# A change to a kernel

A Trainium2 kernel in Tile for eight cores. Each change is traced through the code before it is run; then its result is given, and at the end why.

## The inputs

From the reference program:

~~~python
D_MODEL = 1024
BATCH = 1
SEQ = 512
DEPTH = 1
N_HEADS_A = D_MODEL // 128
HEAD_DIM_A = 64
A_QK_WIDTH = N_HEADS_A * 2 * HEAD_DIM_A
A_V_WIDTH = N_HEADS_A * 2 * HEAD_DIM_A
N_HEADS_B = D_MODEL // 128
DK_B = 128
DV_B = 128
B_QK_WIDTH = N_HEADS_B * DK_B
B_V_WIDTH = N_HEADS_B * DV_B
CONV_B = 4
CHUNK_B = 64
N_BRANCH = 2
D_FF = ((8 * D_MODEL // 3 + 127) // 128) * 128
CONV_FF = 3
D_PLE = 256
N_BUCKETS = 32
MAX_DISTANCE = 128
Q_BLOCK = 128
EPS = 1e-6
NEG_INF = -1e30
SPLITS = (A_QK_WIDTH, A_QK_WIDTH, A_V_WIDTH, B_QK_WIDTH, B_QK_WIDTH, B_V_WIDTH, B_V_WIDTH, N_HEADS_B, N_HEADS_B, N_BRANCH * D_MODEL)
D_IN = sum(SPLITS)
kernel_name = "hybrid_diffattn_gdn_convffn_block"
~~~

The reference program's inputs, by name, type and shape, before any split over the cores:

~~~text
x: bfloat16 [1, 512, 1024]
p: bfloat16 [1, 1, 512, 256]
w_in: bfloat16 [1, 1024, 9232]
attn_norm: bfloat16 [1, 1024]
qnorm_a: bfloat16 [1, 64]
knorm_a: bfloat16 [1, 64]
lam_a: bfloat16 [1, 4, 64]
subln_a: bfloat16 [1, 128]
rel_bias: bfloat16 [32, 8]
conv_b: bfloat16 [1, 4, 3072]
a_log_b: bfloat16 [1, 8]
dt_bias_b: bfloat16 [1, 8]
onorm_b: bfloat16 [1, 128]
w_br_a: bfloat16 [1, 1024, 1024]
w_br_b: bfloat16 [1, 1024, 1024]
w_out: bfloat16 [1, 1024, 1024]
ffn_norm: bfloat16 [1, 1024]
w_up: bfloat16 [1, 1024, 5632]
conv_ff: bfloat16 [1, 3, 5632]
conv_ff_bias: bfloat16 [1, 5632]
w_down: bfloat16 [1, 2816, 1024]
ple_norm: bfloat16 [1, 1024]
w_ple_gate: bfloat16 [1, 1024, 1024]
w_ple_proj: bfloat16 [1, 256, 1024]
~~~

## The kernel

This version passes the check below. Parts that the changes do not touch are left out, as marked.

~~~python
import contextlib
import numpy as np
import concourse.bass as bass
from concourse import mybir
F32 = mybir.dt.float32
F16 = mybir.dt.float16
BF = mybir.dt.bfloat16
AF = mybir.ActivationFunctionType
ALU = mybir.AluOpType
AX = mybir.AxisListType
GROUPS = [list(range(8))]
EPS = 1e-6
LAM_INIT = 0.2
FT = [(0, 128), (128, 128), (256, 96)]
LNEXP = "natural_log_exp_and_others"
def input_shard_spec():
    ax = ("core_a", "core_b", "hbm")
    return {"p": (None, None, ax, None), "w_down": (None, ax, None)}
def _rel_onehot():
    n = np.arange(-127, 513)
    nf = np.maximum(n, 1).astype(np.float32)
    large = 16 + (np.log(nf / np.float32(16)) / np.float32(np.log(8.0)) * np.float32(16)).astype(np.int32)
    b = np.where(n < 16, n, np.minimum(large, 31))
    oh = np.zeros((33, 640), np.float32)
    for c, (nn, bb) in enumerate(zip(n, b)):
        if nn < 0:
            oh[32, c] = -1e30
        else:
            oh[bb, c] = 1.0
    return oh[:, ::-1].copy()
def kernel(tc, ins, outs):
    nc = tc.nc
    V, S, G, SP = nc.vector, nc.scalar, nc.gpsimd, nc.sync
    w_in = ins["w_in"][0]
    pid = nc.partition_id()
# ... lines 36 to 47 left out
    oh_d = nc.inline_tensor(_rel_onehot(), name="oh_d")
    class Chain:
        on = False
        prev = None
        def _run(self, fn, a, k):
            m = fn(*a, **k)
            if self.on and self.prev is not None:
                after(m, self.prev)
            self.prev = m
            return m
        def matmul(self, *a, **k):
            return self._run(nc.tensor.matmul, a, k)
        def transpose(self, *a, **k):
            return self._run(nc.tensor.transpose, a, k)
    T = Chain()
    def after(later, earlier, sync=False):
        cls = mybir.DependencyClass.Sync if sync else mybir.DependencyClass.NoSync
        tc.add_manual_dep(later.ins, earlier.ins.name, mybir.DependencyInfo(cls, mybir.DependencyReason.DATA), reason="order")
    with contextlib.ExitStack() as es:
        const = es.enter_context(tc.sbuf_pool(name="const", bufs=1))
        wts = es.enter_context(tc.sbuf_pool(name="wts", bufs=1))
        mid = es.enter_context(tc.sbuf_pool(name="mid", bufs=1))
# ... lines 70 to 74 left out
        def PS(tag, name, dt=F32, cols=512):
            return ps.tile([128, cols], dt, tag=tag, bufs={"mm": 3, "tp": 1, "g": 4}[tag], name=name)
        def W(shape, dt, name, tag=None, bufs=None, pool=None):
            kw = {}
            if tag:
                kw["tag"] = tag
            if bufs:
                kw["bufs"] = bufs
            return (pool or cur[0]).tile(shape, dt, name=name, **kw)
        oh = const.tile([33, 640], BF, name="oh")
        G.dma_start(out=oh[:], in_=oh_d[:, :])
        rb = const.tile([33, 1], BF, name="rb")
        V.memset(rb[:], 1.0)
        xs = early.tile([128, 4, 1024], BF, name="xs", tag="xs", bufs=1)
        xsrc = ins["x"][0].rearrange("(i p) c -> p i c", p=128)
        ca = const.tile([128, 128], F16, name="ca")
        rows = const.tile([32, 128], BF, name="rows")
        V.memset(rows[:], 0.0)
        SP.dma_start(out=xs[:, 0, :], in_=xsrc[:, 0, :])
        S.dma_start(out=xs[:, 1, :], in_=xsrc[:, 1, :])
        SP.dma_start(out=xs[:, 2, :], in_=xsrc[:, 2, :])
        S.dma_start(out=xs[:, 3, :], in_=xsrc[:, 3, :])
        SP.dma_start(out=ca[:], in_=ca_d[:, :])
        S.dma_start(out=rows[0:8, :], in_=ins["attn_norm"][0].rearrange("(k c) -> k c", c=128))
        G.dma_start(out=rb[0:32, :], in_=ins["rel_bias"][:, bass.ds(pid, 1)], allow_slow_non_contiguous=True)
        rowsc = const.tile([32, 128], BF, name="rowsc")
        V.memset(rowsc[:], 0.0)
        cbr = ins["conv_b"][0].rearrange("j (s c) -> j s c", s=3)
        for s_ in (1, 0, 2):
            G.dma_start(out=rowsc[4 * s_:4 + 4 * s_, :], in_=cbr[:, s_, bass.ds(pid * 128, 128)])
        w_in_r = w_in.rearrange("(k p) c -> p k c", p=128)
        wblk = {}
        def load_wblk(nm, base):
            t = wsm.tile([128, 8, 128], BF, name="w_" + nm, tag="w_" + nm, bufs=1)
            SP.dma_start(out=t[:], in_=w_in_r[:, :, bass.ds(pid * 128 + base, 128)])
            wblk[nm] = t
        wba = early.tile([128, 8, 2], BF, name="wba")
        for j in range(2):
            SP.dma_start(out=wba[:, :, j:j + 1], in_=w_in_r[:, :, bass.ds(pid + (7168 + 8 * j), 1)], allow_slow_non_contiguous=True)
        load_wblk("k", 4096)
        ad = const.tile([128, 2], BF, name="ad")
        cb = const.tile([128, 3 * 128 + 8 * 64], F16, name="cb")
        SP.dma_start(out=cb[:], in_=cb_d[:, :])
        load_wblk("q", 3072)
        rows2 = const.tile([32, 128], BF, name="rows2")
        V.memset(rows2[:], 0.0)
        for r_, nm in ((0, "qnorm_a"), (1, "knorm_a")):
            for j in range(2):
                SP.dma_start(out=rows2[r_:r_ + 1, j * 64:(j + 1) * 64], in_=ins[nm][0:1, :])
        load_wblk("qa", 0)
        SP.dma_start(out=rows2[2:3, :], in_=ins["subln_a"][0:1, :])
        SP.dma_start(out=rows2[3:4, :], in_=ins["onorm_b"][0:1, :])
        load_wblk("ka", 1024)
        SP.dma_start(out=rows2[8:16, :], in_=ins["ffn_norm"][0].rearrange("(k c) -> k c", c=128))
        SP.dma_start(out=rows2[16:24, :], in_=ins["ple_norm"][0].rearrange("(k c) -> k c", c=128))
        load_wblk("v", 5120)
        lamb = const.tile([128, 4, 64], BF, name="lamb")
        SP.dma_start(out=lamb[:].rearrange("p a b -> p (a b)"), in_=ins["lam_a"].rearrange("o a b -> o (a b)").to_broadcast([128, 256]))
        cfr = const.tile([4, 2, 352], BF, name="cfr")
        cfsrc = ins["conv_ff"][0].rearrange("j (g c) -> j g c", g=2)
# ... lines 135 to 138 left out
        x_my = wts.tile([128, 512], BF, name="x_my")
        wgl = []
        def load_wgl(hh, **kw):
            t = early.tile([128, 2, 2048], BF, name="wgl%d" % hh, **kw)
            SP.dma_start(out=t[:], in_=w_in_r[:, 2 * hh:2 * hh + 2, 7184:9232])
            wgl.append(t)
        for hh in range(3):
            load_wgl(hh)
        def load_full(nm, kt=8, later=None, **kw):
            t = wts.tile([128, kt, 1024], BF, name="wf_" + nm, **(dict(kw, bufs=1) if kw else {}))
            src = ins[nm][0].rearrange("(k p) c -> p k c", p=128)
            for hh in range(kt // 2):
                d_ = SP.dma_start(out=t[:, 2 * hh:2 * hh + 2, :], in_=src[:, 2 * hh:2 * hh + 2, :])
                if later is not None:
                    after(d_, later, sync=True)
            return t
        wz = const.tile([128, 512], BF, name="wz")
        V.memset(wz[:], 0.0)
        def warm(n, first=None):
            pz_ = PS("tp", "warm")
            for q_ in range(n):
                m_ = T.matmul(pz_[:], lhsT=wz[:, 0:128], rhs=wz[:], start=True, stop=True)
                if q_ == 0 and first is not None:
                    after(m_, first)
            return m_
        w_last = warm(18)
        id16 = ca[:]
        um16, flip16, pair16 = (cb[:, k * 128:(k + 1) * 128] for k in range(3))
        st64, idc = cb[:, 384:448], cb[:, 448:512]
        lv64 = [cb[:, 512 + k * 64:576 + k * 64] for k in range(6)]
        epst = const.tile([128, 1], F32, name="epst")
        V.memset(epst[:], EPS)
        idb = const.tile([128, 128], BF, name="idb")
        V.tensor_copy(idb[:], id16)
        tpv = PS("tp", "tpv", BF, 32)
        T.transpose(tpv[:], rows[:], idb[0:32, 0:32])
        cols = const.tile([128, 8], F32, name="cols")
        g_attn = lambda k: cols[:, k:k + 1]
# ... lines 177 to 182 left out
        for i in range(4):
            if i % 2 == 0:
                S.activation(junk[:], xs[:, i, :], AF.Square, accum_out=ssx[:, i:i + 1])
            else:
                V.scalar_tensor_tensor(junkv[:], xs[:, i, :], 1.0, xs[:, i, :], ALU.mult, ALU.mult, accum_out=ssx[:, i:i + 1])
        S.activation(rsx[:], ssx[:], AF.Ln, bias=epst[:], scale=1.0 / 1024)
        rsx_done = S.activation(rsx[:], rsx[:], AF.Exp, scale=-0.5)
        for i in range(4):
            dg_last = V.tensor_scalar(dg[:, i, :], id16, rsx[:, i:i + 1], None, ALU.mult)
        after(V.tensor_copy(cols[:], tpv[:, 0:8]), dg_last)
        hT = wsm.tile([128, 8, 512], F16, name="hT", tag="hT", bufs=1)
        for k in range(8):
            pt = PS("g" if k < 4 else "mm" if k < 7 else "tp", "pt")
            for i in range(4):
                pt_m = T.matmul(pt[:, i * 128:(i + 1) * 128], lhsT=xs[:, i, k * 128:(k + 1) * 128], rhs=dg[:, i, :], start=True, stop=True)
            if k % 2:
                hT_act = S.activation(hT[:, k, :], pt[:], AF.Copy, scale=g_attn(k))
            else:
                hT_last = V.tensor_scalar(hT[:, k, :], pt[:], g_attn(k), None, ALU.mult)
        G.dma_start(out=ad[:, 0:1], in_=ins["a_log_b"][0:1, bass.ds(pid, 1)].to_broadcast([128, 1]))
        G.dma_start(out=ad[:, 1:2], in_=ins["dt_bias_b"][0:1, bass.ds(pid, 1)].to_broadcast([128, 1]))
        flipb = const.tile([128, 128], BF, name="flipb")
        G.tensor_copy(flipb[:], flip16)
        id32 = const.tile([128, 128], F32, name="id32")
        G.tensor_copy(id32[:], id16)
        mneg = const.tile([128, 128], F16, name="mneg")
        G.tensor_scalar(mneg[:], um16, -1.0, 30000.0, ALU.add, ALU.mult)
        um32 = const.tile([128, 128], F32, name="um32")
        G.tensor_copy(um32[:], um16)
        pair32 = const.tile([128, 128], F32, name="pair32")
        G.tensor_copy(pair32[:], pair16)
        ones32 = const.tile([128, 128], F32, name="ones32")
        G.memset(ones32[:], 1.0)
        ones_b = const.tile([128, 128], BF, name="ones_b")
        G.memset(ones_b[:], 1.0)
        half_b = const.tile([128, 128], BF, name="half_b")
        G.memset(half_b[:], 0.0)
        for j in range(2):
            G.memset(half_b[j * 64:(j + 1) * 64, j * 64:(j + 1) * 64], 1.0)
        tpc = PS("tp", "tpc", BF, 32)
        T.transpose(tpc[:], rowsc[:], idb[0:32, 0:32])
        colc = const.tile([128, 12], F32, name="colc")
        after(V.tensor_copy(colc[:], tpc[:, 0:12]), hT_last)
        dgc = W([128, 12, 128], F16, "dgc")
        for m in (4, 5, 6, 7):
            dgck = V.tensor_scalar(dgc[:, m, :], id16, colc[:, m:m + 1], None, ALU.mult)
        for m in (0, 1, 2, 3, 8, 9, 10, 11):
            dgc_last = G.tensor_scalar(dgc[:, m, :], id16, colc[:, m:m + 1], 1.0, ALU.mult, ALU.mult)
        load_wgl(3, tag="xs", bufs=1)
        wpp = load_full("w_ple_proj", 2)
        p_my = wts.tile([64, 256], BF, name="p_my")
        SP.dma_start(out=p_my[:], in_=ins["p"][0, 0])
        wbra = load_full("w_br_a", tag="wpg")
        wbrb = load_full("w_br_b")
        for h in range(2):
            SP.dma_start(out=x_my[h * 64:(h + 1) * 64, :], in_=ins["x"][0, bass.ds(pid * 64, 64), h * 512:(h + 1) * 512])
        wout = load_full("w_out")
        def proj(nm, later=None):
            pp = PS("mm", "pp_" + nm)
            for k in range(8):
                m_ = T.matmul(pp[:], lhsT=wblk[nm][:, k, :], rhs=hT[:, k, :], start=(k == 0), stop=(k == 7))
                if later is not None and k == 0:
                    after(m_, later)
            return pp
        def gproj(nm, every=2):
            pp = PS("mm", "pp_" + nm)
            for k in range(8):
                T.matmul(pp[:], lhsT=wblk[nm][:, k, :], rhs=hT[:, k, :], start=(k == 0), stop=(k == 7))
                if k % every == every - 1:
                    yield
            return pp
        def conv(nm, s_, tag, later=None):
            pp = proj(nm, later)
            xp = W([128, 516], F16, "xp", tag="xp", bufs=2)
            V.memset(xp[:, 0:4], 0.0)
            V.tensor_copy(xp[:, 4:516], pp[:])
            pc = PS(tag, "pc_" + nm)
            for j in range(4):
                T.matmul(pc[:], lhsT=dgc[:, s_ * 4 + j, :], rhs=xp[:, 1 + j:513 + j], start=(j == 0), stop=(j == 3))
            return pc
        def sigmoid(src, nm, tag="sge", bufs=2, pool=None, later=None):
            e = W([128, 512], F32, nm, tag=tag, bufs=bufs, pool=pool)
            e0 = S.activation(e[:], src, AF.Exp, scale=-1.0)
            if later is not None:
                after(e0, later)
            S.activation(e[:], e[:], AF.Ln, bias=1.0)
            S.activation(e[:], e[:], AF.Exp, scale=-1.0)
            return e
        T.on = True
        def f_q1():
            nonlocal xpq
            ppq = yield from gproj("q", 1)
            xpq = W([128, 516], F16, "xp", tag="xp", bufs=2)
            G.memset(xpq[:, 0:4], 0.0)
            after(S.copy(xpq[:, 4:516], ppq[:]), rk_last)
        xpq = rk_last = None
        it_q = f_q1()
        pba = PS("g", "pba")
        ppk = PS("mm", "pp_k")
        for k in range(8):
            T.matmul(ppk[:], lhsT=wblk["k"][:, k, :], rhs=hT[:, k, :], start=(k == 0), stop=(k == 7))
            for i in range(4):
                T.matmul(pba[:, i * 2:i * 2 + 2], lhsT=hT[:, k, i * 128:(i + 1) * 128], rhs=wba[:, k, :], start=(k == 0 and i == 0), stop=(k == 7), skip_group_check=True)
        kn = W([128, 512], F16, "kn")
        xpk = W([128, 516], F16, "xp", tag="xp", bufs=2)
        G.memset(xpk[:, 0:4], 0.0)
        next(it_q)
        pbv = pba[:, 0:8].rearrange("p (i j) -> p j i", j=2)
        adf = W([128, 2], F32, "adf")
        after(V.tensor_copy(adf[:], ad[:]), hT_last)
        nea = W([128, 1], F32, "nea")
        after(S.activation(nea[:], adf[:, 0:1], AF.Exp), hT_act)
        beta = W([128, 4], F32, "beta")
        beta_e = S.activation(beta[:], pbv[:, 0, :], AF.Exp, scale=-1.0)
        ya = W([128, 4], F32, "ya")
        yb = W([128, 4], F32, "yb")
        pcks = []
        for h in range(2):
            xpk_last = V.tensor_copy(xpk[:, 4 + h * 256:260 + h * 256], ppk[:, h * 256:(h + 1) * 256])
            if h == 0:
                after(xpk_last, dgck)
                ya_ = V.tensor_scalar(ya[:], pbv[:, 1, :], adf[:, 1:2], None, ALU.add)
                after(ya_, xpk_last)
            else:
                after(xpk_last, ya_)
            pck = PS("g", "pck")
            for j in range(4):
                pck_last = T.matmul(pck[:, 0:256], lhsT=dgc[:, 4 + j, :], rhs=xpk[:, 1 + j + h * 256:257 + j + h * 256], start=(j == 0), stop=(j == 3))
            pcks.append(pck)
            next(it_q)
        ops = [beta_e]
        def act(*a, **k):
            m_ = S.activation(*a, **k)
            after(m_, ops[-1])
            ops.append(m_)
        act(yb[:], ya[:], AF.Abs)
        act(yb[:], yb[:], AF.Exp, scale=-1.0)
        act(yb[:], yb[:], AF.Ln, bias=1.0)
        V.tensor_scalar(beta[:], beta[:], 1.0, None, ALU.add)
        V.reciprocal(beta[:], beta[:])
        beta16 = W([128, 4], F16, "beta16")
        V.tensor_copy(beta16[:], beta[:])
        brow = PS("g", "brow")
        for hb in range(2):
            for c in range(4):
                T.matmul(brow[hb * 64:hb * 64 + 64, c * 64:c * 64 + 64], lhsT=beta16[:, c:c + 1].to_broadcast([128, 64]), rhs=id16[:, hb * 64:hb * 64 + 64], start=True, stop=True)
        for c in range(4):
            T.matmul(brow[0:64, 256 + c * 64:320 + c * 64], lhsT=beta16[:, c:c + 1].to_broadcast([128, 64]), rhs=id16[:, 64:128], start=True, stop=True)
        growm = PS("mm", "growm")
        for i in range(4):
            T.matmul(growm[:, i * 128:(i + 1) * 128], lhsT=id16, rhs=mneg[:], start=(i == 0), stop=False, skip_group_check=True)
        V.scalar_tensor_tensor(ya[:], ya[:], 0.0, yb[:], ALU.max, ALU.add)
        gg = W([128, 4], F32, "gg")
        V.tensor_scalar(gg[:], ya[:], nea[:], -1.0, ALU.mult, ALU.mult)
        T.matmul(pba[:, 16:20], lhsT=um32[:], rhs=gg[:], start=True, stop=True, skip_group_check=True)
        T.matmul(pba[:, 20:24], lhsT=ones32[:], rhs=gg[:], start=True, stop=True, skip_group_check=True)
        gcol = W([128, 8], F32, "gcol")
        ngcol = W([128, 4], F32, "ngcol")
        V.tensor_scalar(ngcol[:], pba[:, 16:20], -1.0, None, ALU.mult)
        for i in range(4):
            T.matmul(growm[:, i * 128:(i + 1) * 128], lhsT=gg[:, i:i + 1].to_broadcast([128, 128]), rhs=um32[:], start=False, stop=True, skip_group_check=True)
        V.tensor_copy(gcol[:], pba[:, 16:24])
        bm = W([128, 4, 64], F32, "bm")
        V.tensor_mul(bm[:], brow[:, 0:256].rearrange("p (a b) -> p a b", a=4), st64.unsqueeze(1).to_broadcast([128, 4, 64]))
        E16 = W([128, 4, 128], F16, "E16", tag="t3", bufs=1)
        sgks, aks, sqks, rks = [[W([128, 256], dt, nm, tag=nm, bufs=2) for _ in range(2)] for dt, nm in ((F32, "sgk"), (F32, "ak"), (BF, "sqk"), (F32, "rk"))]
        for h in range(2):
            act(sgks[h][:], pcks[h][:, 0:256], AF.Exp, scale=-1.0)
            act(sgks[h][:], sgks[h][:], AF.Ln, bias=1.0)
            act(sgks[h][:], sgks[h][:], AF.Exp, scale=-1.0)
            V.tensor_mul(aks[h][:], pcks[h][:, 0:256], sgks[h][:])
        for h in range(2):
            act(sqks[h][:], aks[h][:], AF.Square)
            if h == 0:
                for i in range(4):
                    act(E16[:, i, :], growm[:, i * 128:(i + 1) * 128], AF.Exp, bias=ngcol[:, i:i + 1])
        next(it_q)
        next(it_q)
        pnk = PS("tp", "pnk")
        for h in range(2):
            T.matmul(pnk[:, h * 256:(h + 1) * 256], lhsT=ones_b[:], rhs=sqks[h][:], start=True, stop=True)
            act(rks[h][:], pnk[:, h * 256:(h + 1) * 256], AF.Ln, bias=epst[:])
            act(rks[h][:], rks[h][:], AF.Exp, scale=-0.5)
            if h == 0:
                next(it_q)
        rk_last = ops[-1]
        while next(it_q, 0) is None:
            pass
        Ebc = W([128, 4, 64], F32, "Ebc")
        Eb0 = W([128, 4, 64], F32, "Eb0")
        V.tensor_mul(kn[:, 0:256], aks[0][:], rks[0][:])
        for hb in range(2):
            ph = slice(hb * 64, hb * 64 + 64)
            V.tensor_mul(Ebc[ph], E16[ph, :, ph], bm[ph])
        V.tensor_mul(Eb0[:], Ebc[:], lv64[0].unsqueeze(1).to_broadcast([128, 4, 64]))
        kn_last = V.tensor_mul(kn[:, 256:512], aks[1][:], rks[1][:])
        ng = 2
        HB = [slice(0, 64), slice(64, 128)]
        Bt = [[None] * 6 for _ in range(ng)]
        Tm, U = [None] * ng, [None] * ng
        idr = idc.unsqueeze(1).to_broadcast([128, 2, 64])
        fl = lambda t: t[:].rearrange("p a b -> p (a b)")
        Lts, Bx, KKs = [], [], []
        Uf = W([128, 4, 128], F16, "Uf")
        G.memset(Uf[:], 0.0)
        for g in range(ng):
            KK = PS("g", "KK")
            for c2 in range(2):
# ... lines 391 to 394 left out
                T.matmul(KK[0:64, 128 + c2 * 64:192 + c2 * 64], lhsT=kn[:, c * 128:c * 128 + 64], rhs=kn[:, c * 128 + 64:c * 128 + 128], start=True, stop=True)
            KKs.append(KK)
        for g in range(ng):
            Bt[g][0] = W([128, 2, 64], F16, "Bt0_%d" % g)
            V.tensor_mul(Bt[g][0][:], KKs[g][:, 0:128].rearrange("p (a b) -> p a b", a=2), Eb0[:, 2 * g:2 * g + 2, :])
        for g in range(ng):
            Lt = W([128, 2, 64], F16, "Lt%d" % g)
            V.tensor_mul(Lt[:], KKs[g][:, 0:128].rearrange("p (a b) -> p a b", a=2), Ebc[:, 2 * g:2 * g + 2, :])
            Lts.append(Lt)
        kx = W([64, ng, 128], F32, "kx")
        for g in range(ng):
            S.copy(kx[:, g, :], KKs[g][0:64, 128:256])
        def mk_bt(l):
            for g in range(ng):
                Bt[g][l] = W([128, 2, 64], F16, "Bt%d_%d" % (l, g))
                G.tensor_mul(Bt[g][l][:], Lts[g][:], lv64[l].unsqueeze(1).to_broadcast([128, 2, 64]))
        def blocks():
            for c2 in range(2):
                for hb in range(2):
                    yield c2, HB[hb], slice(c2 * 64, c2 * 64 + 64)
        for g in range(ng):
            pT = PS("g", "pT0")
            for c2, ph, sl in blocks():
                T.matmul(pT[ph, sl], lhsT=Bt[g][0][ph, c2, :], rhs=id16[ph, ph], start=True, stop=True)
            U[g] = W([128, 2, 64], F16, "U", tag="U%d" % g, bufs=2)
            V.tensor_sub(U[g][:], idr, Bt[g][0][:])
            Tm[g] = W([128, 2, 64], F16, "Tm", tag="Tm%d" % g, bufs=2)
            V.tensor_sub(Tm[g][:], idr, pT[:, 0:128].rearrange("p (a b) -> p a b", a=2))
        for l in range(1, 6):
            mk_bt(l)
        Ebx = W([64, 4, 64], F32, "Ebx")
        V.tensor_mul(Ebx[:], brow[0:64, 256:512].rearrange("p (a b) -> p a b", a=4), E16[0:64, :, 64:128])
        for g in range(ng):
            bx = W([64, 2, 64], F16, "Bx%d" % g)
            G.tensor_mul(bx[:], kx[:, g, :].rearrange("p (a b) -> p a b", a=2), Ebx[:, 2 * g:2 * g + 2, :])
            Bx.append(bx)
        raws = {}
        def f_raw(nm):
            pp = yield from gproj(nm)
            r_ = W([128, 512], F32, "raw_" + nm)
            (V.tensor_copy if nm == "qa" else S.copy)(r_[:], pp[:])
            sq = W([128, 512], BF, "sq_" + nm)
            G.tensor_mul(sq[:], r_[:], r_[:])
            raws[nm] = (r_, sq)
        def level(l, n1, n2):
# ... lines 440 to 448 left out
            for g in range(ng):
# ... lines 450 to 459 left out
                un = W([128, 2, 64], F16, "U", tag="U%d" % g, bufs=2)
                S.copy(fl(un), pTU[:, 128:256])
                U[g] = un
            fill(n2)
        def level_x():
            pZs, zns = [], []
            for g in range(ng):
# ... lines 467 to 470 left out
                zn = W([128, 2, 64], F16, "zn", tag="Pn%d" % g, bufs=2)
                V.tensor_scalar(zn[64:128].rearrange("p a b -> p (a b)"), pZ[64:128, 0:128], -1.0, None, ALU.mult)
                zns.append(zn)
            fill(1)
# ... lines 475 to 480 left out
                V.tensor_copy(Uf[0:64, 2 * g:2 * g + 2, 64:128], pZ[0:64, 256:384].rearrange("p (a b) -> p a b", a=2))
        def exchange(pairs, **kw):
            with tc.collective(replica_groups=GROUPS, shared_outs=[d for d, _ in pairs], sems=len(pairs)) as cc:
                for (dst, src), r in zip(pairs, cc.sems):
                    inc = cc.remote_dma_broadcast_einops(dst, src, remote_sem=r, **kw)
                    cc.wait_inc(r, inc, acquire=[dst])
        Bfull = W([128, 512], BF, "Bfull")
        def f_rel():
            rvs = W([1, 640], BF, "rvs")
            for a0, a1 in ((0, 512), (512, 640)):
                prv = PS("tp", "prv")
                T.matmul(prv[0:1, 0:a1 - a0], lhsT=rb[:], rhs=oh[:, a0:a1], start=True, stop=True)
                after(S.copy(rvs[:, a0:a1], prv[0:1, 0:a1 - a0]), rk_last)
            rv = rvs[0:1, 1:513]
            G.dma_start(out=Bfull[:], in_=bass.AP(tensor=rv.tensor, offset=rv.offset, ap=[list(rv.ap[0]), [1, 128], [1, 512]]))
        def f_small():
            nonlocal cols2, gq, neglam
            tpv2 = PS("tp", "tpv2", BF, 32)
            T.transpose(tpv2[:], rows2[:], idb[0:32, 0:32])
            cols2 = const.tile([128, 32], F32, name="cols2")
            V.tensor_copy(cols2[:], tpv2[:])
            V.tensor_scalar(cols2[:, 24:32], cols2[:, 16:24], 1.0 / 64, None, ALU.mult)
            gq = const.tile([128, 4], F32, name="gq")
            V.tensor_scalar(gq[:, 0:1], cols2[:, 0:1], 0.125, None, ALU.mult)
            V.tensor_copy(gq[:, 1:2], cols2[:, 1:2])
            V.tensor_scalar(gq[:, 2:3], cols2[:, 2:3], 1.0 - LAM_INIT, None, ALU.mult)
            nl = W([128, 2], F32, "nl")
            lp = W([128, 2, 64], F32, "lp")
            lv4 = lamb[:].rearrange("p (a b) c -> p a b c", b=2)
            after(V.tensor_mul(lp[:], lv4[:, :, 0, :], lv4[:, :, 1, :]), kn_last)
            V.tensor_reduce(nl[:], lp[:], AX.X, ALU.add)
            S.activation(nl[:], nl[:], AF.Exp)
            neglam = W([128, 1], F32, "neglam")
            V.tensor_sub(neglam[:], nl[:, 1:2], nl[:, 0:1])
            V.tensor_scalar(neglam[:], neglam[:], -LAM_INIT, None, ALU.add)
        cols2 = gq = neglam = None
        def f_q():
            nonlocal qs, sqq
            pcq = PS("mm", "pc_q")
            for j in range(4):
                T.matmul(pcq[:], lhsT=dgc[:, j, :], rhs=xpq[:, 1 + j:513 + j], start=(j == 0), stop=(j == 3))
                if j == 1:
                    yield
            sgq = sigmoid(pcq[:], "sgq", later=rk_last)
            qs = W([128, 512], F16, "qs")
            V.tensor_mul(qs[:], pcq[:], sgq[:])
            sqq = W([128, 512], BF, "sqq")
            S.activation(sqq[:], qs[:], AF.Square, scale=0.128)
        def f_v():
            nonlocal act_v
            pp = yield from gproj("v")
            xp = W([128, 516], F16, "xp", tag="xp", bufs=2)
            G.memset(xp[:, 0:4], 0.0)
            S.copy(xp[:, 4:516], pp[:])
            pcv = PS("mm", "pc_v")
            for j in range(4):
                T.matmul(pcv[:], lhsT=dgc[:, 8 + j, :], rhs=xp[:, 1 + j:513 + j], start=(j == 0), stop=(j == 3))
                if j % 2:
                    yield
            sgv = sigmoid(pcv[:], "sgv")
            act_v = W([128, 512], F16, "act_v")
            V.tensor_mul(act_v[:], pcv[:], sgv[:])
        def f_z():
            nonlocal siluz
            pz = yield from gproj("z")
            sz = sigmoid(pz[:], "sz")
            siluz = W([128, 512], F16, "siluz")
            V.scalar_tensor_tensor(siluz[:], pz[:], cols2[:, 3:4], sz[:], ALU.mult, ALU.mult)
        def f_cols():
            nonlocal egr, beg, kdc, el, qg
            grow = PS("mm", "grow")
            for i in range(4):
                T.matmul(grow[:, i * 128:(i + 1) * 128], lhsT=gg[:, i:i + 1].to_broadcast([128, 128]), rhs=um32[:], start=True, stop=True)
            egr = W([128, 512], F16, "egr")
            S.activation(egr[:], grow[:], AF.Exp)
            egc = W([128, 4], F32, "egc")
            after(S.activation(egc[:], gcol[:, 0:4], AF.Exp), rk_last)
            beg = W([128, 4], F32, "beg")
            V.tensor_mul(beg[:], beta[:], egc[:])
            kdc = W([128, 4], F32, "kdc")
            V.tensor_sub(kdc[:], gcol[:, 4:8], gcol[:, 0:4])
            after(S.activation(kdc[:], kdc[:], AF.Exp), rk_last)
            qg = W([128, 512], F16, "qg")
            G.tensor_mul(qg[:], qs[:], egr[:])
            el = W([128, 4], F32, "el")
            after(S.activation(el[:], gcol[:, 4:8], AF.Exp), rk_last)
        def f_aT():
            nonlocal aT
            QK = PS("mm", "QK")
            for i in range(4):
                sl = slice(i * 128, (i + 1) * 128)
                T.matmul(QK[:, sl], lhsT=kn[:, sl], rhs=qs[:, sl], start=True, stop=True)
            aT = W([128, 512], F16, "aT", tag="t2", bufs=1)
            V.tensor_mul(aT[:], QK[:], E16[:].rearrange("p a b -> p (a b)"))
        def f_tk():
            nonlocal kbeg, kdec
            tk = PS("tp", "tk", F16)
            for i in range(4):
                sl = slice(i * 128, (i + 1) * 128)
                T.transpose(tk[:, sl], kn[:, sl], id16)
            kbeg = W([128, 4, 128], F16, "kbeg")
            kdec = W([128, 4, 128], F16, "kdec")
            V.tensor_mul(kbeg[:], tk[:].rearrange("p (a b) -> p a b", a=4), beg[:].unsqueeze(2).to_broadcast([128, 4, 128]))
            for i in range(4):
                S.activation(kdec[:, i, :], tk[:, i * 128:(i + 1) * 128], AF.Copy, scale=kdc[:, i:i + 1])
        def f_tv():
            nonlocal vb_
            tv = PS("tp", "tv", F16)
            for i in range(4):
                sl = slice(i * 128, (i + 1) * 128)
                T.transpose(tv[:, sl], act_v[:, sl], id16)
            vb_ = W([128, 4, 128], F16, "vb_", tag="t3", bufs=1)
            V.tensor_mul(vb_[:], tv[:].rearrange("p (a b) -> p a b", a=4), beta[:].unsqueeze(2).to_broadcast([128, 4, 128]))
        qs = sqq = qg = act_v = siluz = egr = beg = kdc = el = aT = kbeg = kdec = vb_ = None
        qk = {}
        def f_qk(nm, gi):
            raw, sq = raws[nm]
            pn = PS("mm", "pn_" + nm)
            T.matmul(pn[:], lhsT=half_b[:], rhs=sq[:], start=True, stop=True)
            rn = W([128, 512], F32, "rn_" + nm, tag="rn", bufs=2)
            S.activation(rn[:], pn[:], AF.Ln, bias=epst[:], scale=1.0 / 64)
            S.activation(rn[:], rn[:], AF.Exp, scale=-0.5)
            t = W([128, 512], F16, nm + "n")
            V.scalar_tensor_tensor(t[:], raw[:], gq[:, gi:gi + 1], rn[:], ALU.mult, ALU.mult)
            qk[nm] = t
        va = W([128, 4, 128], F16, "va")
        def f_va():
            pva = PS("mm", "pva")
            for i in range(4):
                for k in range(8):
                    T.matmul(pva[:, i * 128:(i + 1) * 128], lhsT=hT[:, k, i * 128:(i + 1) * 128], rhs=wblk["va"][:, k, :], start=(k == 0), stop=(k == 7))
                yield
            S.copy(va[:].rearrange("p a b -> p (a b)"), pva[:])
# ... lines 614 to 655 left out
        def f_oa():
            nonlocal oaR
            to = PS("tp", "to", F16)
            for qi in range(4):
                T.transpose(to[:, qi * 128:(qi + 1) * 128], oan[:, qi, :], id16)
            oaT = W([128, 512], F16, "oaT", pool=mid)
            V.tensor_scalar(oaT[:], to[:], gq[:, 2:3], None, ALU.mult)
            oaR = W([128, 8, 64], F16, "oaR", pool=mid)
            exchange([(oaR[:], oaT[:].rearrange("p (s f) -> p s f", s=8))], rearrange="R p S f -> S p R f")
# ... lines 665 to 667 left out
        def f_gate(br):
            pgt = PS("mm", "pgt")
            for k in range(8):
                for h in range(2):
                    T.matmul(pgt[h * 64:(h + 1) * 64, :], lhsT=hmy[:, k, :], rhs=wgl[k // 2][:, k % 2, br * 1024 + h * 512:br * 1024 + (h + 1) * 512], start=(k == 0), stop=(k == 7))
                yield
            gates[br] = sigmoid(pgt[:], "gt%d" % br, tag="gt%d" % br, bufs=1, pool=mid)
        ple = W([128, 512], F32, "ple", pool=mid)
        cff = const.tile([128, 24], F32, name="cff")
        def f_ple():
            tpp = PS("tp", "tpp", BF, 128)
            for d in range(2):
                T.transpose(tpp[:, d * 64:(d + 1) * 64], p_my[:, d * 128:(d + 1) * 128], idb[0:64, 0:64])
            pT_ = W([128, 2, 64], BF, "pT_")
            V.tensor_copy(pT_[:].rearrange("p a b -> p (a b)"), tpp[:])
            pple = PS("mm", "pple")
            for d in range(2):
                for h in range(2):
                    T.matmul(pple[h * 64:(h + 1) * 64, :], lhsT=pT_[:, d, :], rhs=wpp[:, d, h * 512:(h + 1) * 512], start=(d == 0), stop=(d == 1))
            S.copy(ple[:], pple[:])
            tcf = PS("tp", "tcf", BF, 64)
            for g_ in range(2):
                for m, (f0, fn) in enumerate(FT):
                    c0 = (g_ * 3 + m) * 4
                    T.transpose(tcf[0:fn, c0:c0 + 4], cfr[:, g_, f0:f0 + fn], idb[0:4, 0:4])
            G.memset(cff[:], 0.0)
            for m, (f0, fn) in enumerate(FT):
# ... lines 695 to 697 left out
        def call(fn, *a):
            r = fn(*a)
            if r is not None:
                yield from r
        done = set()
        def fills():
            for item in ((f_v,), (f_q,), (f_cols,), (f_raw, "qa"), (f_tk,), (f_rel,), (f_small,), (f_aT,), (f_tv,), (f_raw, "ka"), (f_z,),
                         (f_qk, "qa", 0), (f_qk, "ka", 1), (f_va,), (f_A, 0), (f_A, 1), (f_B, 0), (f_A, 2), (f_B, 1), (f_A, 3), (f_B, 2),
                         (f_gate, 1), (f_B, 3), (f_gate, 0), (f_oa,), (f_ple,)):
                yield from call(*item)
                done.add(item[0])
                yield
        it = fills()
        def fill(n):
            for _ in range(n):
                next(it, None)
        def fill_to(fn):
            while fn not in done:
                next(it)
        for l in range(1, 6):
            level(l, 1, 2)
        level_x()
        fill_to(f_tv)
        after(G.tensor_copy(hmy[:], hT[:, :, bass.ds(pid * 64, 64)]), dgc_last)
        wupr = ins["w_up"][0].rearrange("(k p) (g c) -> p k g c", p=128, g=2)
        wups = []
        for k, nm in enumerate(("k", "q", "qa", "ka", "va", "v", "z")):
            t = wsm.tile([128, 2, 352], BF, name="wup%d" % k, tag="w_" + nm, bufs=1)
            SP.dma_start(out=t[:], in_=wupr[:, k, :, bass.ds(pid * 352, 352)])
            wups.append(t[:])
        wmix = wsm.tile([128, 3 * 1024 + 704], BF, name="wmix", tag="hT", bufs=1)
        wups.append(wmix[:, 3072:3776].rearrange("p (g c) -> p g c", g=2))
        SP.dma_start(out=wups[7], in_=wupr[:, 7, :, bass.ds(pid * 352, 352)])
        wdn = wmix[:, 0:3072].rearrange("p (m c) -> p m c", m=3)
        SP.dma_start(out=wdn[:, 0:2, :], in_=ins["w_down"][0, 0:256, :].rearrange("(k p) c -> p k c", p=128))
# ... lines 733 to 745 left out
        mhalf = const.tile([128, 1], F32, name="mhalf")
        V.memset(mhalf[:], -0.5)
        lnb = const.tile([128, 1], F32, name="lnb")
        V.memset(lnb[:], 128.0 * EPS * EPS)
        rno = []
        def o_norm(h):
            sl = slice(h * 256, (h + 1) * 256)
            sq = W([128, 256], BF, "sq_o", tag="sqk", bufs=2)
            S.activation(sq[:], oT[:, sl], AF.Square)
            pn = PS("tp", "pn_o")
            T.matmul(pn[:, 0:256], lhsT=ones_b[:], rhs=sqq[:, sl], start=True, stop=False)
            T.matmul(pn[:, 0:256], lhsT=ones_b[:], rhs=sq[:], start=False, stop=True)
            rn = W([128, 256], F32, "rn_o", tag="sgk", bufs=2)
            S.activation(rn[:], pn[:, 0:256], AF.Ln, bias=lnb[:], scale=1.0 / 128)
            S.activation(rn[:], rn[:], AF.Exp, scale=-0.5)
            rno.append(rn)
# ... lines 762 to 797 left out
        T.on = False
# ... lines 799 to 801 left out
        def tok_mm(lhs, w, name, f=None):
            pm = PS("mm", name)
            n = 512 if f is None else 256
            c0 = 0 if f is None else f * 256
            for k in range(8):
                for h in range(2):
                    T.matmul(pm[h * 64:(h + 1) * 64, 0:n], lhsT=lhs(k), rhs=w[:, k, h * 512 + c0:h * 512 + c0 + n], start=(k == 0), stop=(k == 7))
            return pm
        junk2 = W([128, 512], F16, "junk2")
        HS = [slice(0, 256), slice(256, 512)]
        KO = [(0, 4, 1, 5), (2, 6, 3, 7)]
# ... lines 813 to 828 left out
        def half_mm(lhs, w, name, later=None):
            pms = [PS("mm", name) for _ in range(2)]
            for kh in range(2):
                for f in range(2):
                    for n_, k in enumerate(KO[kh]):
                        for h in range(2):
                            m_ = T.matmul(pms[f][h * 64:(h + 1) * 64, 0:256], lhsT=lhs(kh, k), rhs=w[:, k, h * 512 + f * 256:h * 512 + (f + 1) * 256], start=(kh == 0 and n_ == 0), stop=(kh == 1 and n_ == 3))
                            if later is not None and kh == 0:
                                after(m_, later[f])
            return pms
# ... lines 839 to 846 left out
        def rstd(s_, nm):
            pr = PS("g", "pr_" + nm, F32, 1)
            for f in range(2):
                T.matmul(pr[:], lhsT=pair32[:], rhs=s_[:, f:f + 1], start=(f == 0), stop=(f == 1))
            r = W([128, 1], F32, "rr_" + nm)
            l0 = S.activation(r[:], pr[:], AF.Ln, bias=epst[:], scale=1.0 / 1024)
            l1 = S.activation(r[:], r[:], AF.Exp, scale=-0.5)
            return r, l0, l1
        r1, _, le1 = rstd(s1, "x1")
# ... lines 856 to 874 left out
        def up_mm(m, g_, c):
            f0, fn = FT[m]
            for h in range(2):
                prev = last_up[0]
                last_up[0] = T.matmul(pu[m, g_][0:fn, :].rearrange("p (r t) -> p r t", t=64), lhsT=wups[h * 4 + c][:, g_, f0:f0 + fn], rhs=h2[c][:, :, h, :], start=(c == 0 and h == 0), stop=(c == 3 and h == 1))
                if prev is not None:
                    after(last_up[0], prev)
# ... lines 882 to 892 left out
        for th in range(2):
            for c in range(4):
                for h in range(2):
                    m_ = T.matmul(pu[2, 1][0:fn, th * 256:(th + 1) * 256].rearrange("p (r t) -> p r t", t=64), lhsT=wups[h * 4 + c][:, 1, f0:f0 + fn], rhs=h2[c][:, 4 * th:4 * th + 4, h, :], start=(c == 0 and h == 0 and th == 0), stop=(c == 3 and h == 1), skip_group_check=True)
                    after(m_, last_up[0])
                    last_up[0] = m_
        def acc_taps(m, g_, acc, a0, a1):
            fn = FT[m][1]
            u = pu[m, g_]
            c0 = (g_ * 3 + m) * 4
            S.activation(acc[0:fn, a0:a1], u[0:fn, a0:a1], AF.Identity, bias=cff[0:fn, c0 + 3:c0 + 4], scale=cff[0:fn, c0 + 2:c0 + 3])
            for d in (1, 2):
                b0 = max(a0, d)
                V.scalar_tensor_tensor(acc[0:fn, b0:a1], u[0:fn, b0 - d:a1 - d], cff[0:fn, c0 + 2 - d:c0 + 3 - d], acc[0:fn, b0:a1], ALU.mult, ALU.add)
# ... lines 907 to 1001 left out
~~~

## The check

Each version is built for the chip and then run in the instruction-level simulator with its race detector on. The run must end, and the outputs must be finite and agree with the reference within bounds. A version can fail by a data race, a semaphore race, a deadlock, NaN or inf, wrong values, a read of memory that it has not written, or a refusal by the build. The simulator fills memory that was never written with NaN and refuses most reads of bytes that still belong to an earlier tile. Tile gives a tile its slot at its first write; tiles of one tag take their slots in the order in which the code first writes them, while other ready work may be reordered; a deadlock over slots is found when the kernel is built.

## Change 1, to the kernel above

~~~diff
--- before.py
+++ after.py
@@ -82,7 +82,6 @@
                 kw["bufs"] = bufs
             return (pool or cur[0]).tile(shape, dt, name=name, **kw)
         oh = const.tile([33, 640], BF, name="oh")
-        G.dma_start(out=oh[:], in_=oh_d[:, :])
         rb = const.tile([33, 1], BF, name="rb")
         V.memset(rb[:], 1.0)
         xs = early.tile([128, 4, 1024], BF, name="xs", tag="xs", bufs=1)
@@ -96,12 +95,13 @@
         S.dma_start(out=xs[:, 3, :], in_=xsrc[:, 3, :])
         SP.dma_start(out=ca[:], in_=ca_d[:, :])
         S.dma_start(out=rows[0:8, :], in_=ins["attn_norm"][0].rearrange("(k c) -> k c", c=128))
-        G.dma_start(out=rb[0:32, :], in_=ins["rel_bias"][:, bass.ds(pid, 1)], allow_slow_non_contiguous=True)
         rowsc = const.tile([32, 128], BF, name="rowsc")
         V.memset(rowsc[:], 0.0)
         cbr = ins["conv_b"][0].rearrange("j (s c) -> j s c", s=3)
         for s_ in (1, 0, 2):
             G.dma_start(out=rowsc[4 * s_:4 + 4 * s_, :], in_=cbr[:, s_, bass.ds(pid * 128, 128)])
+        G.dma_start(out=oh[:], in_=oh_d[:, :])
+        G.dma_start(out=rb[0:32, :], in_=ins["rel_bias"][:, bass.ds(pid, 1)], allow_slow_non_contiguous=True)
         w_in_r = w_in.rearrange("(k p) c -> p k c", p=128)
         wblk = {}
         def load_wblk(nm, base):
@@ -190,9 +190,20 @@
         for i in range(4):
             dg_last = V.tensor_scalar(dg[:, i, :], id16, rsx[:, i:i + 1], None, ALU.mult)
         after(V.tensor_copy(cols[:], tpv[:, 0:8]), dg_last)
+        tpc = PS("tp", "tpc", BF, 32)
+        T.transpose(tpc[:], rowsc[:], idb[0:32, 0:32])
+        colc = const.tile([128, 12], F32, name="colc")
+        after(V.tensor_copy(colc[:], tpc[:, 0:12]), dg_last)
+        dgc = W([128, 12, 128], F16, "dgc")
+        dgc_last = None
+        for m in (4, 5, 6, 7, 0, 1, 2, 3, 8, 9, 10, 11):
+            d_ = G.tensor_scalar(dgc[:, m, :], id16, colc[:, m:m + 1], 1.0, ALU.mult, ALU.mult)
+            if dgc_last is not None:
+                after(d_, dgc_last)
+            dgc_last = d_
         hT = wsm.tile([128, 8, 512], F16, name="hT", tag="hT", bufs=1)
         for k in range(8):
-            pt = PS("g" if k < 4 else "mm" if k < 7 else "tp", "pt")
+            pt = PS("g" if 3 <= k < 7 else "mm", "pt")
             for i in range(4):
                 pt_m = T.matmul(pt[:, i * 128:(i + 1) * 128], lhsT=xs[:, i, k * 128:(k + 1) * 128], rhs=dg[:, i, :], start=True, stop=True)
             if k % 2:
@@ -219,15 +230,14 @@
         G.memset(half_b[:], 0.0)
         for j in range(2):
             G.memset(half_b[j * 64:(j + 1) * 64, j * 64:(j + 1) * 64], 1.0)
-        tpc = PS("tp", "tpc", BF, 32)
-        T.transpose(tpc[:], rowsc[:], idb[0:32, 0:32])
-        colc = const.tile([128, 12], F32, name="colc")
-        after(V.tensor_copy(colc[:], tpc[:, 0:12]), hT_last)
-        dgc = W([128, 12, 128], F16, "dgc")
-        for m in (4, 5, 6, 7):
-            dgck = V.tensor_scalar(dgc[:, m, :], id16, colc[:, m:m + 1], None, ALU.mult)
-        for m in (0, 1, 2, 3, 8, 9, 10, 11):
-            dgc_last = G.tensor_scalar(dgc[:, m, :], id16, colc[:, m:m + 1], 1.0, ALU.mult, ALU.mult)
+        T.on = True
+        prv = PS("tp", "prv")
+        T.matmul(prv[0:1, :], lhsT=rb[:], rhs=oh[:, 1:513], start=True, stop=True)
+        rvs = W([1, 512], BF, "rvs")
+        after(V.tensor_copy(rvs[:], prv[0:1, :]), hT_last)
+        Bfull = W([128, 512], BF, "Bfull")
+        rv = rvs[0:1, :]
+        after(G.dma_start(out=Bfull[:], in_=bass.AP(tensor=rv.tensor, offset=rv.offset, ap=[list(rv.ap[0]), [1, 128], [1, 512]])), dgc_last)
         load_wgl(3, tag="xs", bufs=1)
         wpp = load_full("w_ple_proj", 2)
         p_my = wts.tile([64, 256], BF, name="p_my")
@@ -274,8 +284,15 @@
             ppq = yield from gproj("q", 1)
             xpq = W([128, 516], F16, "xp", tag="xp", bufs=2)
             G.memset(xpq[:, 0:4], 0.0)
-            after(S.copy(xpq[:, 4:516], ppq[:]), rk_last)
-        xpq = rk_last = None
+            pps["q"] = ppq
+        def f_v1():
+            nonlocal xpv
+            ppv = yield from gproj("v")
+            xpv = W([128, 516], F16, "xp", tag="xp", bufs=2)
+            G.memset(xpv[:, 0:4], 0.0)
+            pps["v"] = ppv
+        xpq = xpv = rk_last = None
+        pps = {}
         it_q = f_q1()
         pba = PS("g", "pba")
         ppk = PS("mm", "pp_k")
@@ -300,7 +317,6 @@
         for h in range(2):
             xpk_last = V.tensor_copy(xpk[:, 4 + h * 256:260 + h * 256], ppk[:, h * 256:(h + 1) * 256])
             if h == 0:
-                after(xpk_last, dgck)
                 ya_ = V.tensor_scalar(ya[:], pbv[:, 1, :], adf[:, 1:2], None, ALU.add)
                 after(ya_, xpk_last)
             else:
@@ -309,7 +325,8 @@
             for j in range(4):
                 pck_last = T.matmul(pck[:, 0:256], lhsT=dgc[:, 4 + j, :], rhs=xpk[:, 1 + j + h * 256:257 + j + h * 256], start=(j == 0), stop=(j == 3))
             pcks.append(pck)
-            next(it_q)
+            if h == 0:
+                next(it_q)
         ops = [beta_e]
         def act(*a, **k):
             m_ = S.activation(*a, **k)
@@ -322,18 +339,24 @@
         V.reciprocal(beta[:], beta[:])
         beta16 = W([128, 4], F16, "beta16")
         V.tensor_copy(beta16[:], beta[:])
+        tpv2 = PS("tp", "tpv2", BF, 32)
+        T.transpose(tpv2[:], rows2[:], idb[0:32, 0:32])
+        cols2 = const.tile([128, 32], F32, name="cols2")
+        V.tensor_copy(cols2[:], tpv2[:])
+        gq = const.tile([128, 4], F32, name="gq")
+        growm = PS("mm", "growm")
+        for i in range(4):
+            T.matmul(growm[:, i * 128:(i + 1) * 128], lhsT=id16, rhs=mneg[:], start=(i == 0), stop=False, skip_group_check=True)
         brow = PS("g", "brow")
         for hb in range(2):
             for c in range(4):
                 T.matmul(brow[hb * 64:hb * 64 + 64, c * 64:c * 64 + 64], lhsT=beta16[:, c:c + 1].to_broadcast([128, 64]), rhs=id16[:, hb * 64:hb * 64 + 64], start=True, stop=True)
         for c in range(4):
             T.matmul(brow[0:64, 256 + c * 64:320 + c * 64], lhsT=beta16[:, c:c + 1].to_broadcast([128, 64]), rhs=id16[:, 64:128], start=True, stop=True)
-        growm = PS("mm", "growm")
-        for i in range(4):
-            T.matmul(growm[:, i * 128:(i + 1) * 128], lhsT=id16, rhs=mneg[:], start=(i == 0), stop=False, skip_group_check=True)
         V.scalar_tensor_tensor(ya[:], ya[:], 0.0, yb[:], ALU.max, ALU.add)
         gg = W([128, 4], F32, "gg")
         V.tensor_scalar(gg[:], ya[:], nea[:], -1.0, ALU.mult, ALU.mult)
+        next(it_q)
         T.matmul(pba[:, 16:20], lhsT=um32[:], rhs=gg[:], start=True, stop=True, skip_group_check=True)
         T.matmul(pba[:, 20:24], lhsT=ones32[:], rhs=gg[:], start=True, stop=True, skip_group_check=True)
         gcol = W([128, 8], F32, "gcol")
@@ -351,22 +374,22 @@
             act(sgks[h][:], sgks[h][:], AF.Ln, bias=1.0)
             act(sgks[h][:], sgks[h][:], AF.Exp, scale=-1.0)
             V.tensor_mul(aks[h][:], pcks[h][:, 0:256], sgks[h][:])
-        for h in range(2):
-            act(sqks[h][:], aks[h][:], AF.Square)
-            if h == 0:
-                for i in range(4):
-                    act(E16[:, i, :], growm[:, i * 128:(i + 1) * 128], AF.Exp, bias=ngcol[:, i:i + 1])
-        next(it_q)
-        next(it_q)
+        act(sqks[0][:], aks[0][:], AF.Square)
+        V.tensor_mul(sqks[1][:], aks[1][:], aks[1][:])
+        for i in range(4):
+            act(E16[:, i, :], growm[:, i * 128:(i + 1) * 128], AF.Exp, bias=ngcol[:, i:i + 1])
+        while next(it_q, 0) is None:
+            pass
+        it_v = f_v1()
+        next(it_v)
         pnk = PS("tp", "pnk")
         for h in range(2):
             T.matmul(pnk[:, h * 256:(h + 1) * 256], lhsT=ones_b[:], rhs=sqks[h][:], start=True, stop=True)
             act(rks[h][:], pnk[:, h * 256:(h + 1) * 256], AF.Ln, bias=epst[:])
             act(rks[h][:], rks[h][:], AF.Exp, scale=-0.5)
-            if h == 0:
-                next(it_q)
+            next(it_v)
         rk_last = ops[-1]
-        while next(it_q, 0) is None:
+        for _ in it_v:
             pass
         Ebc = W([128, 4, 64], F32, "Ebc")
         Eb0 = W([128, 4, 64], F32, "Eb0")
@@ -401,13 +424,20 @@
             Lt = W([128, 2, 64], F16, "Lt%d" % g)
             V.tensor_mul(Lt[:], KKs[g][:, 0:128].rearrange("p (a b) -> p a b", a=2), Ebc[:, 2 * g:2 * g + 2, :])
             Lts.append(Lt)
+        act(xpq[:, 4:516], pps["q"][:], AF.Copy)
         kx = W([64, ng, 128], F32, "kx")
         for g in range(ng):
-            S.copy(kx[:, g, :], KKs[g][0:64, 128:256])
+            act(kx[:, g, :], KKs[g][0:64, 128:256], AF.Copy)
+        act(xpv[:, 4:516], pps["v"][:], AF.Copy)
         def mk_bt(l):
             for g in range(ng):
                 Bt[g][l] = W([128, 2, 64], F16, "Bt%d_%d" % (l, g))
-                G.tensor_mul(Bt[g][l][:], Lts[g][:], lv64[l].unsqueeze(1).to_broadcast([128, 2, 64]))
+                m_ = (V if l == 1 else G).tensor_mul(Bt[g][l][:], Lts[g][:], lv64[l].unsqueeze(1).to_broadcast([128, 2, 64]))
+                if bt_prev[0] is not None and l > 1:
+                    after(m_, bt_prev[0])
+                if l > 1:
+                    bt_prev[0] = m_
+        bt_prev = [None]
         def blocks():
             for c2 in range(2):
                 for hb in range(2):
@@ -484,36 +514,22 @@
                 for (dst, src), r in zip(pairs, cc.sems):
                     inc = cc.remote_dma_broadcast_einops(dst, src, remote_sem=r, **kw)
                     cc.wait_inc(r, inc, acquire=[dst])
-        Bfull = W([128, 512], BF, "Bfull")
-        def f_rel():
-            rvs = W([1, 640], BF, "rvs")
-            for a0, a1 in ((0, 512), (512, 640)):
-                prv = PS("tp", "prv")
-                T.matmul(prv[0:1, 0:a1 - a0], lhsT=rb[:], rhs=oh[:, a0:a1], start=True, stop=True)
-                after(S.copy(rvs[:, a0:a1], prv[0:1, 0:a1 - a0]), rk_last)
-            rv = rvs[0:1, 1:513]
-            G.dma_start(out=Bfull[:], in_=bass.AP(tensor=rv.tensor, offset=rv.offset, ap=[list(rv.ap[0]), [1, 128], [1, 512]]))
         def f_small():
-            nonlocal cols2, gq, neglam
-            tpv2 = PS("tp", "tpv2", BF, 32)
-            T.transpose(tpv2[:], rows2[:], idb[0:32, 0:32])
-            cols2 = const.tile([128, 32], F32, name="cols2")
-            V.tensor_copy(cols2[:], tpv2[:])
-            V.tensor_scalar(cols2[:, 24:32], cols2[:, 16:24], 1.0 / 64, None, ALU.mult)
-            gq = const.tile([128, 4], F32, name="gq")
-            V.tensor_scalar(gq[:, 0:1], cols2[:, 0:1], 0.125, None, ALU.mult)
-            V.tensor_copy(gq[:, 1:2], cols2[:, 1:2])
-            V.tensor_scalar(gq[:, 2:3], cols2[:, 2:3], 1.0 - LAM_INIT, None, ALU.mult)
+            nonlocal neglam
             nl = W([128, 2], F32, "nl")
             lp = W([128, 2, 64], F32, "lp")
             lv4 = lamb[:].rearrange("p (a b) c -> p a b c", b=2)
             after(V.tensor_mul(lp[:], lv4[:, :, 0, :], lv4[:, :, 1, :]), kn_last)
             V.tensor_reduce(nl[:], lp[:], AX.X, ALU.add)
             S.activation(nl[:], nl[:], AF.Exp)
+            G.tensor_scalar(cols2[:, 24:32], cols2[:, 16:24], 1.0 / 64, None, ALU.mult)
+            G.tensor_scalar(gq[:, 0:1], cols2[:, 0:1], 0.125, None, ALU.mult)
+            G.tensor_copy(gq[:, 1:2], cols2[:, 1:2])
+            G.tensor_scalar(gq[:, 2:3], cols2[:, 2:3], 1.0 - LAM_INIT, None, ALU.mult)
             neglam = W([128, 1], F32, "neglam")
             V.tensor_sub(neglam[:], nl[:, 1:2], nl[:, 0:1])
             V.tensor_scalar(neglam[:], neglam[:], -LAM_INIT, None, ALU.add)
-        cols2 = gq = neglam = None
+        neglam = None
         def f_q():
             nonlocal qs, sqq
             pcq = PS("mm", "pc_q")
@@ -528,13 +544,9 @@
             S.activation(sqq[:], qs[:], AF.Square, scale=0.128)
         def f_v():
             nonlocal act_v
-            pp = yield from gproj("v")
-            xp = W([128, 516], F16, "xp", tag="xp", bufs=2)
-            G.memset(xp[:, 0:4], 0.0)
-            S.copy(xp[:, 4:516], pp[:])
             pcv = PS("mm", "pc_v")
             for j in range(4):
-                T.matmul(pcv[:], lhsT=dgc[:, 8 + j, :], rhs=xp[:, 1 + j:513 + j], start=(j == 0), stop=(j == 3))
+                T.matmul(pcv[:], lhsT=dgc[:, 8 + j, :], rhs=xpv[:, 1 + j:513 + j], start=(j == 0), stop=(j == 3))
                 if j % 2:
                     yield
             sgv = sigmoid(pcv[:], "sgv")
@@ -701,7 +713,7 @@
                 yield from r
         done = set()
         def fills():
-            for item in ((f_v,), (f_q,), (f_cols,), (f_raw, "qa"), (f_tk,), (f_rel,), (f_small,), (f_aT,), (f_tv,), (f_raw, "ka"), (f_z,),
+            for item in ((f_v,), (f_q,), (f_cols,), (f_raw, "qa"), (f_tk,), (f_aT,), (f_tv,), (f_small,), (f_raw, "ka"), (f_z,),
                          (f_qk, "qa", 0), (f_qk, "ka", 1), (f_va,), (f_A, 0), (f_A, 1), (f_B, 0), (f_A, 2), (f_B, 1), (f_A, 3), (f_B, 2),
                          (f_gate, 1), (f_B, 3), (f_gate, 0), (f_oa,), (f_ple,)):
                 yield from call(*item)
~~~

### Trace

1. The diff in order, without judgement.
 - The `oh` and `rb` DMAs move after the three `rowsc` DMAs on the same GpSimd queue.
 - `tpc`, `colc` and `dgc` move ahead of `hT`. All twelve `dgc` writes go to GpSimd, chained, and `pt` uses "mm" for k=0,1,2,7 and "g" for k=3..6.
 - `T.on = True` comes earlier. `prv` becomes one 512-column matmul, `rvs` shrinks from `[1, 640]` to `[1, 512]`, and the `Bfull` DMA moves up.
 - `f_q1` only stores `pps["q"]`. A new `f_v1` makes `xpv` (tag "xp", 2 slots) and `pps["v"]`.
 - `after(xpk_last, dgck)` goes, and the `next(it_q)` calls are rearranged.
 - `tpv2`, `cols2` and `gq` are created early; `growm` comes before `brow`.
 - `sqks[1]` is computed on VectorE. The `xpq`, `kx` and `xpv` copies join the `act` chain. `mk_bt(1)` goes to VectorE, and the others are chained on GpSimd.
 - `f_rel` is removed, `f_small` and `f_v` are trimmed, and `fills` is reordered.

2. Queue move of `oh` and `rb`. Is anything read before it is loaded? The only reader of both is the `prv` matmul, `lhsT=rb[:], rhs=oh[:, 1:513]`, written after the DMAs, so Tile sees write then read. Row 32 of `rb` keeps 1.0 from `V.memset(rb[:], 1.0)`; the DMA fills rows 0:32. Nothing is uncovered here.

3. The "tp" slot (1 buffer). First writes run `warm`, `tpv`, `tpc`, `prv`, `tpv2`, `pnk`. `tpv` is freed by the `cols` copy, `tpc` by the `colc` copy, `prv` by the `rvs` copy (behind `hT_last`), and `tpv2` by the `cols2` copy. Could a chain edge close a cycle? `colc` is ordered after `dg_last`, which needs no `tpc`; `hT_last` needs only `pt` tiles, which now use no "tp" slot. No cycle among these.

4. `pt` slots. "mm" has 3: k=0,1,2 fill them and k=7 reuses one after its `hT` evacuation. "g" has 4: k=3,4,5,6. Each `pt` is read by one `hT` write on ScalarE or VectorE, so slots return without dependence on later work.

5. `dgc` on GpSimd. The operands are `id16` and `colc`, both SBUF, so the ban on GpSimd touching PSUM is not met. The form with `1.0, ALU.mult, ALU.mult` gives the same product. `pck` reads `dgc[:, 4..7]`, a tracked write-read pair, so dropping `after(xpk_last, dgck)` removes only a scheduling hint. `dgc_last` is still the last GpSimd write when `hmy` uses it.

6. The bias row. The unchanged source pattern is `ap=[list(rv.ap[0]), [1, 128], [1, 512]]`. For outer index a and inner index b it reads element offset + a + b.
 - First: a=0, b=0 reads offset + 0. Middle: a=64, b=256 reads offset + 320. Last: a=127, b=511 reads offset + 638. So 639 consecutive elements are needed.
 - Before: `rvs` had 640 columns, filled in two parts (0..511 and 512..639), and `rv = rvs[0:1, 1:513]` put the offset at 1. The last read was 1 + 638 = 639, the final element.
 - After: `rvs = W([1, 512], BF, "rvs")`, `rv = rvs[0:1, :]`, offset 0. The last read is element 638 of a row whose last element is 511.

7. Is the excess hidden by the pattern or by the width of another write? The row for a=0 ends at 511 and is inside. The row for a=1 already reaches 512. The row for a=64 reaches 575, and the row for a=127 runs from 127 to 638, with 127 elements (512..638) outside, 254 bytes past the tile's 1024. The matmul produces only `oh[:, 1:513]`, 512 values, and the copy writes only `rvs[:]`. Nothing ever computes the values for `oh` columns 513..639 in this version.

8. Does the source wrap or clip at the end of the row? The Trainium skill's DMA engine page says an SBUF-side DMA pattern past the end of its tensor inside a partition does not wrap; it reads whatever is allocated after the tensor there. Those bytes belong to no write of `rvs`: they are padding, unwritten bytes or another tile. No dependency recorded through `rvs` can make them valid. This is an access out of bounds on every core and every schedule, and it is early, before the projections.

9. Remaining places: generators. `gproj("q", 1)` yields 8 times; there are three explicit `next(it_q)` calls, and `while next(it_q, 0) is None` takes the rest until it returns 0, after `pps["q"] = ppq` has run. `gproj("v")` yields 4 times: one call, two in the `pnk` loop, then `for _ in it_v` finishes it. `xpq` and `xpv` are therefore bound before `act(xpq[:, 4:516], ...)` and `act(xpv[:, 4:516], ...)`, and `nonlocal xpv` has its binding in `xpq = xpv = rk_last = None`.

10. "xp" and "mm" slots. "xp" order is `xpk`, `xpq`, `xpv`; `xpv` takes `xpk`'s slot once the `pck` matmuls have read it, and those precede in the PE chain. "mm" order is `ppk`, `pp_q`, `growm`, `pp_v`; `pp_v` takes `ppk`'s bank after the two `xpk` copies. `growm` is freed by the E16 activations, which need `ngcol`, hence the `pba` matmuls, all written before `pp_v`. `pp_q` waits for `act(xpq...)`, after `rks` in the act chain, with no need of a further bank first. That holds together.

11. `growm` before `brow`: these are different banks, and the first `growm` matmul has `start=(i == 0)`, with the others adding into columns whose bits were cleared. The PSUM page says such a write overwrites where the bit is clear, so the seed is right. `f_small` writes `gq` and `cols2[:, 24:32]` from GpSimd, SBUF only; it precedes `f_qk` in `fills`. `mk_bt(1)` on VectorE has SBUF operands from partition 0. The bodies of `f_A`, `f_B`, `f_cols`, `level` and `level_x` are partly left out and are not judged.

12. Weighing. The slot, generator and chain changes close. The `Bfull` DMA does not: it reads 127 elements beyond `rvs`, independently of scheduling. The forecast is an out-of-bounds or unwritten read at that DMA. NaN in the bias or wrong values would be only the later sign of the same fault if the read were let through; a build refusal of the pattern is a lesser possibility.

Verdict before the run: it reads memory that it has not written, or goes out of bounds (chance of passing: 3 in 100).

### Result

The version read memory that it had not written, or went out of bounds.

~~~text
concourse.bass_interp.WorkerFailure: Worker process crashed during simulation: 1 (exit code 1), 2 (exit code 1), 3 (exit code 1), 4 (exit code 1), 5 (exit code 1), 6 (exit code 1), 7 (exit code 1), 8 (exit code 1)
Worker 1 raised ValueError: rvs_314: access pattern [[512, 1], [1, 128], [1, 512]] at element offset 0, with 2-byte elements, spans bytes [0, 1278) of each partition, counted from the tensor's first byte there, but the tensor's bytes there are [0, 1024). On trn2 a run past the end does not wrap into the next partition: it lands on whatever is allocated after the tensor in the same one. Keep the access inside the tensor, or allocate one tensor that covers the whole range
(The other workers' errors are in this exception's `raised`, and on stderr.)
~~~

## Trying a fix

Steps 6 to 8 of the trace already found this fault. The message's [0, 1278) is (127 + 511 + 1) elements of 2 bytes from offset 0; its [0, 1024) is the 512-column `rvs`. The repair must supply all 639 bias values; this one does so at the original offset of 1.

~~~diff
--- before.py
+++ after.py
@@ -232,10 +232,11 @@
             G.memset(half_b[j * 64:(j + 1) * 64, j * 64:(j + 1) * 64], 1.0)
         T.on = True
-        prv = PS("tp", "prv")
-        T.matmul(prv[0:1, :], lhsT=rb[:], rhs=oh[:, 1:513], start=True, stop=True)
-        rvs = W([1, 512], BF, "rvs")
-        after(V.tensor_copy(rvs[:], prv[0:1, :]), hT_last)
+        rvs = W([1, 640], BF, "rvs")
+        for a0, a1 in ((0, 512), (512, 640)):
+            prv = PS("tp", "prv")
+            T.matmul(prv[0:1, 0:a1 - a0], lhsT=rb[:], rhs=oh[:, a0:a1], start=True, stop=True)
+            after(V.tensor_copy(rvs[:, a0:a1], prv[0:1, 0:a1 - a0]), hT_last)
         Bfull = W([128, 512], BF, "Bfull")
-        rv = rvs[0:1, :]
+        rv = rvs[0:1, 1:513]
         after(G.dma_start(out=Bfull[:], in_=bass.AP(tensor=rv.tensor, offset=rv.offset, ap=[list(rv.ap[0]), [1, 128], [1, 512]])), dgc_last)
         load_wgl(3, tag="xs", bufs=1)
~~~

The DMA now reads elements 1 to 639 of a written 640-element row. The second `prv` waits for the first copy to free the one "tp" slot; that copy needs only earlier matmuls and `hT_last`, so no cycle follows. The row grows by 256 bytes to its size before the change. The remaining risk is a fault in the reordered generators or left-out level bodies that the crash hid, so passing is likely but not certain. Chance of passing: 80 in 100.

The patched version passed the check.

The run confirms that the widened row closes the fault; the version was not run on a chip. The patch cures the fault and keeps the early bias row, but gives up the single `prv` matmul and the narrower `rvs`. With one "tp" buffer and `T.on = True`, the second `prv` matmul and all later chained TensorE work wait for the first `rvs` copy. A bank of another tag would take the second `prv` off that slot.

## Why change 1 failed

The deciding rule, stated by the message and by the Trainium skill's DMA page, is that a run past the end of a tensor does not wrap. The 640-column `rvs`, filled in two parts, protected the same pattern before. By `oh[:, ::-1]`, the lost columns hold n = -1 to -127, the -1e30 entries. A chip would be harmed: those `Bfull` cells would come from whatever follows `rvs`; wrong outputs are likely.

The trace in hindsight. The forecast was right, and step 6 decided it.

Step 3 is false in "`hT_last` needs only `pt` tiles": it also reads `g_attn(k)`, a column of `cols`, copied from the "tp" tile `tpv`. No cycle follows.

Step 5 is false in "`dgc_last` is still the last GpSimd write": it is the last `dgc` write; `flipb`, `half_b`, `Uf` and others are written by GpSimd in later lines.

Step 1 is false in "`f_q1` only stores `pps["q"]`": it still runs the projection, makes `xpq` and clears its first four columns; only the copy left it. Step 10 is too short in "with no need of a further bank first": `rks` reads `pnk`, a "tp" bank, and the `pnk` matmuls follow the first `pp_v` matmuls in the PE chain. Neither bank waits for the `xpq` copy, so no cycle follows there either.

The result settles step 12's doubt about a build refusal: the failure came during simulation. The patched version's pass supports the conclusions of steps 3, 4, 9 and 10 on slots and generators. Step 11 is false in listing `f_cols` among the bodies partly left out: that body is printed whole.

To carry over. When a change alters a tile that a hand-built access pattern uses, or the pattern's offset, steps or counts, add to the offset the step times (count - 1) of each free dimension (for steps that are not negative). Check that this last element lies inside the tile's row and, for a read, that every element the pattern names was written.
